# A change to a kernel

A Trainium2 kernel in Tile. Each change is traced through the code before it is run; then its result is given, and at the end why.

## The inputs

From the reference program:

~~~python
D_MODEL = 1024
BATCH = 1
SEQ = 512
DEPTH = 1
D_MIX = D_MODEL
D_CONF = D_MIX // 4
D_ATT = D_MIX // 4
D_SC = D_MIX // 4
D_POOL = D_MIX - D_CONF - D_ATT - D_SC
HEAD_DIM = 64
N_ATT_HEADS = D_ATT // HEAD_DIM
CONF_KERNEL = 31
SC_KERNEL = 3
POOL_WINDOWS = (2, 4, 8, 16)
N_POOL_GROUPS = len(POOL_WINDOWS)
POOL_GROUP_DIM = D_POOL // N_POOL_GROUPS
D_FF = 4 * D_MODEL
D_PLE = 256
Q_BLOCK = 128
EPS = 1e-6
SPLITS = (2 * D_CONF, D_ATT, D_ATT, D_ATT, N_ATT_HEADS, D_SC, D_SC, D_SC, D_POOL)
D_IN = sum(SPLITS)
SPLIT_IDX = tuple(int(s) for s in np.cumsum(SPLITS)[:-1])
HQ_A = 8
HKV_A = 2
DH_A = 64
WINDOW = 128
BLOCK_A = 128
H_B = 4
DK_B = 128
DV_B = 256
GK_RANK = 16
GATE_NORMALIZER = 16.0
CHUNK_B = 64
SUB_B = 16
D_FF_2 = 2816
CONV_W = 3
QA_W = HQ_A * DH_A
KVA_W = HKV_A * DH_A
QKB_W = H_B * DK_B
VB_W = H_B * DV_B
SPLITS_2 = (QA_W, KVA_W, KVA_W, QKB_W, QKB_W, VB_W, VB_W, GK_RANK, D_MODEL, D_MODEL)
_drawn_inputs = setup_inputs
def setup_inputs(seed=0):
    out = dict(first_inputs(seed))
    for name, value in second_inputs(seed + 1).items():
        if name != "x":
            out[name + "_2"] = value
    return out
def setup_inputs(seed=0):
    import zlib
    import numpy as np
    out = dict(_drawn_inputs(seed))
    spreads = {}
    factors = {'b_forget': 8.0,
     'conf_ln_g': 3.285,
     'conf_ln_b': 8.0,
     'pool_scale': 2.877,
     'g_ple_pre': 5.432,
     'ln_mix_g_2': 3.074,
     'q_norm_g_2': 8.0,
     'k_norm_g_2': 8.0,
     'sinks_2': 200.0,
     'b_gk_2': 7.726,
     'gla_norm_g_2': 7.176,
     'ln_ffn_g_2': 2.71,
     'conv_b_2': 8.0}
    for name, (base, spread) in spreads.items():
        noise = np.random.default_rng([zlib.crc32(name.encode()), seed]).standard_normal(out[name].shape)
        drawn = base * np.exp(spread * noise) if base else spread * noise
        out[name] = jnp.asarray(drawn.astype(out[name].dtype))
    for name, factor in factors.items():
        out[name] = (out[name] * factor).astype(out[name].dtype)
    return out
~~~

## The kernel

This version passes the check below. Parts that the changes do not touch are left out, as marked.

~~~python
import itertools
from contextlib import ExitStack
import numpy as np
import concourse.bacc as bacc
import concourse.bass as bass
import concourse.tile as tile
from concourse import mybir
from concourse.bass_utils import run_bass_kernel_spmd
F32 = mybir.dt.float32
F32R = mybir.dt.float32r
BF16 = mybir.dt.bfloat16
U8 = mybir.dt.uint8
# ... lines 13 to 15 left out
AX = mybir.AxisListType
P = 128
S = 512
D = 1024
KT = D // P
NB = S // P
# ... lines 22 to 29 left out
HCUT = (0, 11, 22, 32)
LEVELS = (64, 32, 16, 8, 4, 2, 1)
Z1 = dict(conf_a=0, conf_b=256, q=512, k=768, v=1024, f=1280, sc_h=1284, sc_b=1540, sc_c=1796, pool=2052)
Z2 = dict(qa=0, ka=512, va=640, qb=768, kb=1280, vb=1792, rb=2816, gk=3840, ga=3856, gb=4880)
_PRM = [
    ("g_mix_post", 8), ("g_mlp_pre", 8), ("g_mlp_post", 8), ("g_ple_pre", 8), ("g_ple_post", 8),
    ("g_mix_pre", 8), ("conf_dw", 2 * CONF_KERNEL), ("conf_ln_g", 2), ("conf_ln_b", 2), ("w_sc", 6),
    ("pool_scale", 2), ("b_forget", 4), ("pool_inv", 2), ("pool_cnt", 32),
# ... lines 38 to 48 left out
def weight_plan():
    plan = []
    def chunk(name, blocks, pool=False):
        plan.append((name, blocks, pool))
    def kouter(name, tiles, ks, per=2, pool=0):
        for n, i in enumerate(range(0, len(ks), per)):
            chunk(name, [(k, c) for k in ks[i : i + per] for c in tiles], pool and n % pool == pool - 1)
    def mtile(name, c, ks, per=8, pool=False):
        for i in range(0, len(ks), per):
            chunk(name, [(k, c) for k in ks[i : i + per]], pool)
    k8 = list(range(8))
    z = Z1
# ... lines 61 to 68 stand in the diff
            mtile("w_in", _range(z[n] + t * P), k8, pool=n != "sc_h")
    for t in range(2):
        mtile("w_in", _range(z["pool"] + t * P), k8, pool=t == 0)
    chunk("w_conf_pw", [(k, _range(m * P)) for m in range(2) for k in range(2)])
    kouter("w_out", [_range(m * P) for m in range(4)], [4, 5, 6, 7, 2, 3, 0, 1])
    for m in range(4, 8):
# ... lines 75 to 79 left out
    kouter("w_up", [_range(i * P) for i in range(4)], k8, pool=2)
# ... lines 81 to 86 left out
    kouter("w_ple_gate", [_range(i * P) for i in range(4)], k8, pool=2)
# ... lines 88 to 90 left out
    kouter("w_in_2", [_range(z["qa"] + j * 64, 64) + _range(z["qa"] + (4 + j) * 64, 64) for j in range(4)], k8, pool=2)
    mtile("w_in_2", _range(z["ka"]), k8)
    kouter("w_in_2", [_range(z["gk"], 16) + _range(z["va"]) + _range(z["vb"], 256)], k8)
    def head(h):
# ... lines 95 to 97 left out
        mtile("w_in_2", _range(z["qb"] + h * P), k8)
        mtile("w_in_2", _range(z["kb"] + h * P), k8)
# ... lines 100 to 116 left out
    kouter("w_out_2", [_range(i * P) for i in range(4)], k8)
    for m in range(4, 8):
        mtile("w_out_2", _range(m * P), k8)
    kouter("w_ffn_in_2", [_range(0), _range(D_FF_2), _range(P), _range(D_FF_2 + P)], k8)
# ... lines 121 to 138 left out
        self.bd, self.parts = bd, []
        self.a = None
    def add(self, src, scale=1.0, last=False, eng=None, first=False):
        bd = self.bd
        if self.a is None:
            self.a = bd.sp.tile([P, S], F32, tag="acc", name=bd.name("acc"), bufs=2)
            self.parts.append(self.a)
            if first:
                bd.nc.gpsimd.tensor_tensor(self.a, src, src, ALU.mult)
            else:
                bd.nc.scalar.activation(self.a, src, AF.Square, scale=scale)
            return
        q = bd.sp.tile([P, S], F32, tag="sq", name=bd.name("sq"), bufs=2)
        bd.nc.scalar.activation(q, src, AF.Square, scale=scale)
        if last:
            self.parts.append(q)
        else:
            (eng or bd.nc.vector).tensor_tensor(self.a, self.a, q, ALU.add)
class Builder:
    def __init__(self, tc, A, ctx):
        self.tc, self.nc, self.A, self.ctx = tc, tc.nc, A, ctx
# ... lines 160 to 162 left out
        self.sp = ctx.enter_context(tc.tile_pool(name="sp", bufs=1))
# ... lines 164 to 166 left out
    def name(self, s):
        self.n += 1
        return f"{s}_{self.n}"
    def load_consts(self):
# ... lines 171 to 181 left out
        self.ident, self.ucat, self.bsel = cf[:, 0:128], cf[:, 128:256], cf[:, 256:258]
        self.ones = c.tile([P, P], F32, name="ones")
# ... lines 184 to 188 left out
    def load_more_consts(self):
# ... lines 190 to 192 left out
        self.identb = c.tile([P, P], BF16, name="identb")
        nc.vector.tensor_copy(self.identb, self.ident)
        self.cmask = c.tile([P, P], BF16, name="cmask")
# ... lines 196 to 206 left out
        self.hlg = c.tile([P, 2], F32, name="hlg")
        nc.vector.tensor_scalar(self.hlg, self.p("conf_ln_g"), 0.5, None, ALU.mult)
        self.hlb = c.tile([P, 2], F32, name="hlb")
        nc.vector.tensor_scalar(self.hlb, self.p("conf_ln_b"), 0.5, None, ALU.mult)
# ... lines 211 to 216 left out
    def p(self, n, i=None, w=1):
        o, tot = PRM[n]
        if i is None:
            return self.prm[:, o : o + tot]
        return self.prm[:, o + i : o + i + w]
# ... lines 222 to 229 left out
    def _split(self, i):
# ... lines 231 to 235 left out
        with self.tc.high_priority():
            nc.scalar.activation(hi[:, :cols], raw[:, :cols], AF.Copy)
            eng = nc.gpsimd if PLAN[i][2] else nc.vector
            eng.tensor_tensor(lo[:, :cols], raw[:, :cols], hi[:, :cols].bitcast(F32), ALU.subtract)
        self.spl.append((hi, lo))
    def prefetch(self):
        while len(self.raws) < min(len(PLAN), self.wpos + LOAD_AHEAD):
            self._dma(len(self.raws))
        while len(self.spl) < min(len(PLAN), self.wpos + SPLIT_AHEAD):
            self._split(len(self.spl))
    def nextw(self, ahead=True):
        i = self.wpos
        self.wpos += 1
        if ahead:
            self.prefetch()
        while len(self.raws) <= i:
            self._dma(len(self.raws))
        while len(self.spl) <= i:
            self._split(len(self.spl))
        hi, lo = self.spl[i]
        out, c = [], 0
        for _, cols in PLAN[i][1]:
            out.append((hi[:, c : c + len(cols)], lo[:, c : c + len(cols)]))
            c += len(cols)
        return out
    def spawn(self, delay, gen):
        task = [self.clock + delay, gen]
        self.tasks.append(task)
        return task
    def tick(self, us):
        self.clock += us
        for task in list(self.tasks):
            if task[0] <= self.clock:
                self._step(task)
    def _step(self, task):
        d = next(task[1], None)
        if d is None:
            self.tasks.remove(task)
        else:
            task[0] = self.clock + d
    def finish(self, task):
        while task in self.tasks:
            self._step(task)
    def mm3(self, ps, w, x, first, last, **kw):
        mm = self.nc.tensor.matmul
        (wh, wl), (xh, xl) = w, x
        mm(ps, wl, xh, start=first, stop=False, **kw)
        mm(ps, wh, xh, start=False, stop=False, **kw)
        mm(ps, wh, xl, start=False, stop=last, **kw)
    def mm3_tok(self, ps, x, w, first, last):
        mm = self.nc.tensor.matmul
        (wh, wl), (xh, xl) = w, x
        mm(ps, xh, wl, start=first, stop=False)
        mm(ps, xh, wh, start=False, stop=False)
# ... lines 290 to 296 stand in the diff
        for i in range(0, len(ks), per):
# ... lines 298 to 303 stand in the diff
                        mm(pss[m], w[a * nm + m][0], xh, start=True, stop=False)
                    for m in range(nm):
                        mm(pss[m], w[a * nm + m][1], xh, start=False, stop=False)
                else:
                    for m in range(nm):
                        wh, wl = w[a * nm + m]
                        mm(pss[m], wl, xh, start=False, stop=False)
                        mm(pss[m], wh, xh, start=False, stop=False)
                self.tick(nm * 0.43)
                for m in range(nm):
                    wh, wl = w[a * nm + m]
                    mm(pss[m], wh, xl, start=False, stop=last)
                self.tick(nm * 0.215)
        return pss
    def mtile(self, xs, ks=range(8), per=8, ps=None):
        ps = self.mmps() if ps is None else ps
        ks = list(ks)
        for i in range(0, len(ks), per):
            w = self.nextw()
            for a, k in enumerate(ks[i : i + per]):
                self.mm3(ps, w[a], xs[k], i + a == 0, i + a == len(ks) - 1)
                self.tick(0.645)
        return ps
    def split(self, src, hi, lo, scale=None):
        nc = self.nc
        h32 = hi.bitcast(F32)
        if scale is None:
            nc.scalar.activation(hi, src, AF.Copy)
            nc.vector.tensor_tensor(lo, src, h32, ALU.subtract)
        else:
            nc.scalar.activation(hi, src, AF.Copy if isinstance(scale, float) else AF.Identity, scale=scale)
            nc.vector.scalar_tensor_tensor(lo, src, scale, h32, ALU.mult, ALU.subtract)
    def rsqrt(self, r, src, scale, between=lambda: None):
        V = self.nc.vector
        w = src.shape[1]
        x, t = (self.sp.tile([P, w], F32, tag=f"nr{i}{w}", name=self.name("nr"), bufs=2) for i in "xt")
        V.tensor_scalar(x, src, scale, EPS, ALU.mult, ALU.add)
# ... lines 341 to 348 left out
    def rstd_tok(self, parts, scale, sel=None, n=1, tag="rc", ptag="aux", sqrt=False):
        nc = self.nc
        sel = self.ones[:, :1] if sel is None else sel
        ps = self.aux("st", ptag)
        for i, a in enumerate(parts):
            for b in range(NB):
                self.mm(
                    ps[:, b * n : (b + 1) * n], a[:, b * P : (b + 1) * P], sel, start=(i == 0 and b == 0),
                    stop=(i == len(parts) - 1), skip_group_check=True,
                )
        r = self.sp.tile([P, NB * n], F32, tag=tag, name=self.name(tag), bufs=3)
        if sqrt:
            nc.scalar.activation(r, ps[:, : NB * n], AF.Sqrt, bias=self.eps, scale=scale)
            nc.vector.reciprocal(r, r)
        else:
            self.rsqrt(r, ps[:, : NB * n], scale)
        return r
    def diag(self, r, s):
        V = self.nc.vector
# ... lines 368 to 370 left out
        V.tensor_tensor(rl, r, rh.bitcast(F32), ALU.subtract)
        idb = self.ident.rearrange("p (o k) -> p o k", o=1).to_broadcast([P, n, P])
# ... lines 373 to 378 left out
    def bcast(self, r, ptag="aux"):
        ps = self.aux("bc", ptag)
        self.dgs()
        dg = self.dgh.bitcast(F32)
        idb = self.ident.rearrange("p (o k) -> p o k", o=1).to_broadcast([P, 2, P])
        for i in range(2):
            s = slice(i * 256, i * 256 + 256)
            rb = r[:, 2 * i : 2 * i + 2].rearrange("p (b o) -> p b o", o=1).to_broadcast([P, 2, P])
            self.nc.vector.tensor_tensor(dg[:, s].rearrange("p (b k) -> p b k", b=2), idb, rb, ALU.mult)
            self.mm(ps[:, s], self.ones, dg[:, s], start=True, stop=True)
        return ps
    def bcast_later(self, r, ptag, delay):
        self.dgs()
        self.diag(r, slice(0, S))
        yield delay
        ps = self.aux("bc", ptag)
        self.bcast_mm(ps, slice(0, S))
        return ps
    def dgs(self):
        self.dgh, self.dgl = (self.sp.tile([P, S], F32R, tag="dg" + i, name=self.name("dg"), bufs=1) for i in "hl")
    def to_sb(self, ps):
        R = self.sp.tile([P, S], F32, tag="rst", name=self.name("R"), bufs=1)
        self.nc.scalar.activation(R, ps, AF.Copy)
        return R
    def rchain(self, sq, scale, ptag="aux", sqrt=False):
# ... lines 404 to 409 stand in the diff
        hi = pool.tile([P, S], F32R, tag=tag + "h", name=self.name(tag + "h"), bufs=bufs)
        lo = pool.tile([P, S], F32R, tag=tag + "l", name=self.name(tag + "l"), bufs=bufs)
        return hi, lo
    def psum_phase(self, ctx, name, **tags):
        self.banks, self.cycle = {}, itertools.cycle(["mm"])
        for tag, bufs in tags.items():
            pool = self.tc.tile_pool(name=name + tag, bufs=bufs, space=bass.MemoryType.PSUM, reuse_waits="tile")
            self.banks[tag] = ctx.enter_context(pool)
    def aux(self, what, tag="aux"):
        return self.banks[tag].tile([P, S], F32, tag=tag, name=self.name(what))
    def mmps(self):
        return self.aux("mm", next(self.cycle))
    def post_norm(self, sq, mg, gpost, gpre, spill=None, fill=None):
        nc = self.nc
        sq2 = self.sumsq()
        xs = []
        V, SC = nc.vector, nc.scalar
        E = mybir.EngineType
        with self.tc.manual_schedule(engines={E.DVE, E.Activation, E.PE}):
            fill = fill() if fill else iter(())
            ev = [next(fill, None)]
            r = self.rstd_tok(sq.parts, 1.0 / D, ptag="sw", sqrt=True)
            ev.append(next(fill, None))
            R = self.bcast(r, "sw")
            ev += fill
            for m in range(8):
                if m < len(ev) and ev[m]:
                    ev[m]()
                V.scalar_tensor_tensor(mg[m], mg[m], gpost[:, m : m + 1], R, ALU.mult, ALU.mult)
                V.tensor_tensor(self.h[m], self.h[m], mg[m], ALU.add)
                hi, lo = self.pair(self.xp, "x", 8)
                xs.append((hi, lo))
                SC.activation(hi, self.h[m], AF.Identity, scale=self.p(gpre, m))
# ... lines 443 to 450 left out
    def lo_split(self, m, xs, gpre):
        hi, lo = xs[m]
        self.nc.vector.scalar_tensor_tensor(lo, self.h[m], self.p(gpre, m), hi.bitcast(F32), ALU.mult, ALU.subtract)
    def block1_mixer(self):
        nc, A = self.nc, self.A
        V, SC = nc.vector, nc.scalar
        hip = self.tc.high_priority
        with self.tc.tile_pool(name="m1", bufs=1) as pl, ExitStack() as ctx:
            self.psum_phase(ctx, "ps1", mm=4, lg=2, pt=1, aux=1)
            def t(tag, bufs, shape=None, dt=F32):
                return pl.tile(shape or [P, S], dt, tag=tag, name=self.name(tag), bufs=bufs)
            xs = []
            sq = self.sumsq()
            for k in range(8):
                hi, lo = self.pair(self.xp, "x", 8)
                self.split(self.h[k], hi, lo, self.p("g_mix_pre", k))
# ... lines 467 to 476 stand in the diff
                up = t("pad", 4, [P, S + 32])
                nc.gpsimd.memset(up[:, :30], 0.0)
                with hip():
                    V.tensor_tensor(th, pb, R, ALU.mult)
                    V.tensor_tensor(ga, pa, R, ALU.mult)
                SC.activation(th, th, AF.Tanh, scale=0.5)
                V.scalar_tensor_tensor(up[:, 30 : 30 + S], th, 1.0, ga, ALU.add, ALU.mult)
                conv.append(up)
            self.load_more_consts()
            wpool = t("wpool", 1, [P, 256])
            nc.sync.dma_start(wpool, A["wpool"])
            one256 = t("one256", 1, [P, P])
            V.memset(one256, 1.0 / 256.0)
            w = self.nextw() + self.nextw()
            vtok = t("vtok", 1, [P, NB, 256])
            lf = t("lf", 1, [P, NB, 4])
            for b in range(NB):
                ps = self.mmps()[:, :260]
# ... lines 495 to 558 stand in the diff
                with hip():
                    V.tensor_tensor(cs, pc, R, ALU.mult)
                V.tensor_tensor(cs, cs, R, ALU.mult)
                ph = self.mtile(xs)
                gp = t("pad", 4, [P, S + 32])
                nc.gpsimd.memset(gp[:, :2], 0.0)
                with hip():
                    V.tensor_tensor(gp[:, 2 : 2 + S], cs, ph, ALU.mult)
                pb = self.mtile(xs)
                y, bR = t("s", 4), t("s", 4)
                with hip():
                    V.tensor_tensor(bR, pb, R, ALU.mult)
                V.tensor_scalar(y, gp[:, 0:S], self.p("w_sc", 3 * i), None, ALU.mult)
                for j in (1, 2):
                    V.scalar_tensor_tensor(y, gp[:, j : j + S], self.p("w_sc", 3 * i + j), y, ALU.mult, ALU.add)
# ... lines 574 to 579 stand in the diff
                nc.gpsimd.memset(vp[:, :16], 0.0)
                with hip():
                    V.tensor_tensor(vp[:, 16 : 16 + S], pv, R, ALU.mult)
                s2 = t("pad2", 2, [P, S + 32])
                V.tensor_tensor(s2[:, 2 : 16 + S], vp[:, 2 : 16 + S], vp[:, 1 : 15 + S], ALU.add)
                s4 = t("pad2", 2, [P, S + 32])
                if i == 0:
                    V.tensor_tensor(s4[64:, 16 : 16 + S], s2[64:, 16 : 16 + S], s2[64:, 14 : 14 + S], ALU.add)
                    parts = ((0, s2), (64, s4))
                else:
# ... lines 590 to 594 left out
                    parts = ((0, s8), (64, s16))
                d = t("s", 4)
                hd = t("hd", 2, [P, 16])
                for o, s in parts:
                    V.scalar_tensor_tensor(
                        d[o : o + 64, :], s[o : o + 64, 16 : 16 + S], self.p("pool_inv", i)[o : o + 64],
                        vp[o : o + 64, 16 : 16 + S], ALU.mult, ALU.subtract,
# ... lines 602 to 611 stand in the diff
                u = t("cu", 2)
                V.tensor_scalar(u, up[:, 0:S], self.hconf[:, i * 31 : i * 31 + 1], None, ALU.mult)
# ... lines 614 to 646 stand in the diff
                SC.activation(mg[m], ps, AF.Copy)
# ... lines 648 to 654 stand in the diff
                evac(m, self.mtile(mix))
        return sq, mg
    def block1_mlp(self, sq, mg, spill):
        nc, A = self.nc, self.A
        V, SC = nc.vector, nc.scalar
        hip = self.tc.high_priority
        with self.tc.tile_pool(name="f1", bufs=1, reuse_waits="tile") as pl, ExitStack() as ctx:
            self.cycle = itertools.cycle(["mm"] * 4 + ["gl"] * 2)
            def t(tag, bufs, shape=None, dt=F32):
                return pl.tile(shape or [P, S], dt, tag=tag, name=self.name(tag), bufs=bufs)
            pe = []
            def ple_proj():
                p_ = self.nextw()
                w = self.nextw(False)
                for m in range(4):
                    ps = self.mmps()
                    for k in range(2):
                        self.mm3(ps, w[2 * m + k], p_[k], k == 0, k == 1)
                    e = t("pe", 8)
# ... lines 674 to 680 stand in the diff
                SC.activation(a, a, AF.Square)
                pr = self.pair(pl, "hid", HCUT[1])
                self.split(a, *pr)
                return pr
            hid = {}
            rt = self.spawn(19.0, self.rchain(sq, 1.0 / D, "sw", True))
            pss = self.kouter(4, xs)
            pss.append(self.mtile(xs))
            self.finish(rt)
            R = self.R
            sq = self.sumsq()
            for i, ps in enumerate(pss):
                hid[i] = up_evac(ps)
            for c in range(len(HCUT) - 1):
                ks = range(HCUT[c], HCUT[c + 1])
                for m in ks:
                    if m >= 5:
                        hid[m] = up_evac(self.mtile(xs))
                for m in range(8):
                    ps = self.mtile(hid, ks, 6)
                    if c == 0:
                        SC.activation(mg[m], ps, AF.Copy)
                    else:
                        V.tensor_tensor(mg[m], mg[m], ps, ALU.add)
                    if c == len(HCUT) - 2:
                        sq.add(mg[m], last=(m == 7))
            xs, sq = self.post_norm(sq, mg, self.p("g_mlp_post"), "g_ple_pre", fill=ple_proj)
            rt = self.spawn(19.0, self.rchain(sq, 1.0 / D, "sw", True))
            pss = self.kouter(4, xs)
            pss.append(self.mtile(xs))
            self.finish(rt)
            R = self.R
            sq = self.sumsq()
            def gate_evac(m, ps):
                a = t("s", 3)
                V.tensor_tensor(a, ps, R, ALU.mult)
                SC.activation(a, a, AF.Tanh, scale=0.5)
                V.scalar_tensor_tensor(pe[m], a, 1.0, pe[m], ALU.add, ALU.mult)
                sq.add(pe[m], 0.5, eng=nc.gpsimd)
            for m, ps in enumerate(pss):
                gate_evac(m, ps)
            gate_evac(5, self.mtile(xs))
            st, bc = self.aux("st", "sw"), self.aux("bc", "sw")
            self.dgs()
            r = self.sp.tile([P, NB], F32, tag="rc", name=self.name("rc"), bufs=3)
            parts = sq.parts + [self.sp.tile([P, S], F32, tag="sq", name=self.name("sq"), bufs=2) for _ in range(2)]
            def sums(i, hf):
                for b in (2 * hf, 2 * hf + 1):
                    self.mm(
                        st[:, b : b + 1], parts[i][:, b * P : (b + 1) * P], self.ones[:, :1], start=(i == 0 and b == 0),
                        stop=(i == 2), skip_group_check=True,
                    )
            def first_sums():
                sums(0, 0)
                sums(0, 1)
                yield from ()
# ... lines 737 to 772 left out
            last = [(self.mmps(), t("s", 3)) for m in (6, 7)]
# ... lines 774 to 779 left out
            task = self.spawn(1.3, chain(0))
# ... lines 781 to 795 left out
            def start(k, s):
                for m in range(4):
                    self.mm3(
                        zqp[m][:, s], w[4 * k + m], [x[:, s] for x in xs2[k]], k == 0 and s is ha, False,
                        skip_group_check=True,
# ... lines 801 to 805 left out
            task = self.spawn(0.0, chain(1))
# ... lines 807 to 821 left out
            sq = self.sumsq()
# ... lines 823 to 827 left out
            norm = self.spawn(7.0, self.rchain(sq, 1.0 / D, "gl"))
# ... lines 829 to 835 left out
    def block2_mixer(self, xs, norm, zqp, spill):
        nc, A = self.nc, self.A
        V, SC = nc.vector, nc.scalar
        hp = self.tc.high_priority
        with ExitStack() as ctx:
            pl = ctx.enter_context(self.tc.tile_pool(name="m2", bufs=1, reuse_waits="tile"))
            self.cycle = itertools.cycle(["mm"])
            gctx = ctx.enter_context(ExitStack())
            gl = gctx.enter_context(self.tc.tile_pool(name="m2g", bufs=1, reuse_waits="tile"))
            def t(tag, dt=F32):
                return (pl if tag in "wy" else gl).tile([P, S], dt, tag=tag, name=self.name(tag), bufs=BUFS2[tag])
            def g_(tag, bufs, shape, dt=F32):
                return gl.tile(shape, dt, tag=tag, name=self.name(tag), bufs=bufs)
            def tok_group(dst, n, per):
                pss = [self.mmps()[:, :n] for _ in range(NB)]
# ... lines 851 to 865 left out
            kps = self.mtile(xs, ps=self.aux("mm", "sw"))
            self.finish(norm)
            rc, R = self.rc, self.R
# ... lines 869 to 906 left out
            def log_gates():
# ... lines 908 to 912 left out
                l1 = [t("gt") for _ in range(4)]
# ... lines 914 to 946 left out
            def gla_head(h, q, k, b, vh):
# ... lines 948 to 994 left out
                def transposed():
                    pt = self.aux("kt", "gl")
                    for c in range(NB - 1):
                        nc.tensor.transpose(pt[:, c * P : (c + 1) * P], ke[:, c * P : (c + 1) * P], self.ident)
                    SC.activation(kT[:, :384], pt[:, :384], AF.Copy)
# ... lines 1000 to 1023 left out
                sq = self.sumsq()
                for e in range(2):
                    po = self.aux("po", "gl")
# ... lines 1027 to 1052 left out
            def head_gate(h):
                for e in range(2):
                    ps = self.mtile(xs)
                    z_, th = t("gz"), t("y")
# ... lines 1057 to 1061 left out
            def swa_block(n):
                k0 = 128 if n == 0 else 0
                wd = 256 - k0
                pr = [t("w") for _ in range(4)]
                pts = [t("w") for _ in range(4)]
                for jj in range(2):
                    mx, nm, es, l = (g_(x, 2, [P, 4]) for x in ("mx", "nmx", "es", "l"))
# ... lines 1069 to 1080 left out
                    with hp():
# ... lines 1082 to 1087 left out
                        for j in (2 * jj, 2 * jj + 1):
                            for g in range(2):
                                i = 2 * (j % 2) + g
                                SC.activation(
                                    pr[j][:, g * 256 : g * 256 + wd], lgs[g][:, (j % 2) * 256 : (j % 2) * 256 + wd], AF.Exp,
                                    scale=rqs[:, i : i + 1], bias=nm[:, i : i + 1], accum_out=l[:, i : i + 1],
# ... lines 1094 to 1100 left out
                parts = (1,) if n == 0 else (0, 1)
                for part in parts:
                    for g in range(2):
                        pt = self.aux("pt", "sw")
# ... lines 1105 to 1110 left out
                po = self.aux("po", "sw")
# ... lines 1112 to 1147 left out
            for j in range(4):
                pr = (t("w", F32R), t("w", F32R))
# ... lines 1150 to 1165 left out
            mp = ctx.enter_context(self.tc.tile_pool(name="m2m", bufs=1, reuse_waits="tile"))
            hp2 = self.ctx.enter_context(self.tc.tile_pool(name="hp2", bufs=1, side="right", reuse_waits="tile"))
# ... lines 1168 to 1172 left out
            for i in range(8):
                pr = self.pair(self.xp, "x", 8) if i >= 2 else self.pair(mp, "yb", 2)
# ... lines 1175 to 1177 left out
            for m in range(8):
# ... lines 1179 to 1182 left out
                pr = self.pair(mp, "mr", 8)
                self.split(ga[m], *pr, 0.5)
                mr.append(pr)
            sq = self.sumsq()
            xs2 = []
            def evac(m, ps):
                V.tensor_tensor(self.h[m], self.h[m], ps, ALU.add)
                pr = self.pair(self.xp, "x", 8)
                self.split(self.h[m], *pr, self.p("ln_ffn_g", m))
                xs2.append(pr)
                sq.add(self.h[m], eng=nc.gpsimd)
            for m, ps in enumerate(self.kouter(4, mr)):
# ... lines 1195 to 1197 left out
        return xs2, sq
    def block2_ffn(self, xs, sq):
        nc, A = self.nc, self.A
        V, SC = nc.vector, nc.scalar
        with self.tc.tile_pool(name="f2", bufs=1, reuse_waits="tile") as pl, ExitStack() as ctx:
            self.psum_phase(ctx, "ps4", mm=7, aux=1)
            def t(tag, bufs, shape=None, dt=F32):
                return pl.tile(shape or [P, S], dt, tag=tag, name=self.name(tag), bufs=bufs)
            hid = []
            def evac(i, pa, pu):
                za = t("za", 2, [P, S + 2])
                nc.gpsimd.memset(za[:, :2], 0.0)
                V.tensor_tensor(za[:, 2:], pa, R, ALU.mult)
# ... lines 1211 to 1214 left out
                th = t("th", 2)
                SC.activation(th, c, AF.Tanh, scale=0.5)
                V.scalar_tensor_tensor(c, th, 1.0, c, ALU.add, ALU.mult)
                V.tensor_tensor(th, pu, R, ALU.mult)
                V.tensor_tensor(c, c, th, ALU.mult)
                pr = self.pair(pl, "hid", HT2 // 2 + 1)
                self.split(c, *pr, 0.5)
                hid.append(pr)
            norm = self.spawn(15.0, self.rchain(sq, 1.0 / D))
            pss = self.kouter(4, xs)
            self.finish(norm)
            R = self.R
            evac(0, pss[0], pss[1])
            evac(1, pss[2], pss[3])
            for half in range(2):
                ks = range(HT2 // 2 * half, HT2 // 2 * (half + 1))
                for i in ks:
# ... lines 1232 to 1235 left out
                for m in range(8):
                    ps = self.mtile(hid, ks, 6)
# ... lines 1238 to 1240 left out
BUFS2 = dict(w=16, ya=4, qk=4, b=4, at=2, gt=4, gz=2, y=8)
def build(tc, A):
    nc = tc.nc
    with ExitStack() as ctx:
        bd = Builder(tc, A, ctx)
        dr = ctx.enter_context(tc.tile_pool(name="dr", bufs=1, space=bass.MemoryType.DRAM))
# ... lines 1247 to 1252 stand in the diff
                h = hp.tile([P, S], F32, name=f"h{k}")
                nc.sync.dma_start(h, A["xT"][k])
                bd.h.append(h)
                bd._dma(k)
# ... lines 1257 to 1263 stand in the diff
        xs, sq = bd.block2_mixer(xs, norm, zqp, spill)
        psum.close()
        bd.block2_ffn(xs, sq)
        assert bd.wpos == len(PLAN)
def _layout(i):
    f = np.float32
    g = {k: np.asarray(v) for k, v in i.items()}
    W = {
# ... lines 1272 to 1275 left out
        "p": g["p"][0, 0].T, "w_branch_a_2": g["w_branch_a_2"][0].reshape(2, 4, 64, D).transpose(1, 0, 2, 3).reshape(512, D),
# ... lines 1277 to 1279 left out
    for (name, blocks, _), cols in zip(PLAN, CHUNK_COLS):
# ... lines 1281 to 1293 left out
    for n, w in enumerate(POOL_WINDOWS):
# ... lines 1295 to 1297 left out
    prm = dict(
        g_mix_post=tiles(g["g_mix_post"]), g_mlp_pre=tiles(g["g_mlp_pre"]), g_mlp_post=tiles(g["g_mlp_post"]),
        g_ple_pre=tiles(g["g_ple_pre"]), g_ple_post=tiles(g["g_ple_post"]), g_mix_pre=tiles(g["g_mix_pre"]),
        conf_dw=tiles(g["w_conf_dw"][0]), conf_ln_g=tiles(g["conf_ln_g"]), conf_ln_b=tiles(g["conf_ln_b"]),
        w_sc=tiles(g["w_sc"][0]), pool_scale=tiles(g["pool_scale"]), b_forget=rep(g["b_forget"][0]),
# ... lines 1303 to 1307 left out
    prm = np.concatenate([prm[n] for n, _ in _PRM], 1)
# ... lines 1309 to 1321 left out
    wpool = np.zeros((P, 256), f)
# ... lines 1323 to 1325 left out
    return dict(
        wst=wst, xT=np.ascontiguousarray(g["x"][0].T).reshape(8, P, S), prm=np.ascontiguousarray(prm, f), cf=cf, masks=masks,
        wpool=wpool, wgk=np.ascontiguousarray(g["w_gk_up_2"][0]),
# ... lines 1329 to 1338 left out
~~~

## The check

Each version is built for the chip and then run in the instruction-level simulator with its race detector on. The run must end, and the outputs must be finite and agree with the reference within bounds. A version can fail by a data race, a semaphore race, a deadlock, NaN or inf, wrong values, a read of memory that it has not written, or a refusal by the build. The simulator fills memory that was never written with NaN and refuses most reads of bytes that still belong to an earlier tile. Tile gives a tile its slot at its first write; tiles of one tag take their slots in the order in which the code first writes them, while other ready work may be reordered; a deadlock over slots is found when the kernel is built.

## Change 1, to the kernel above

~~~diff
--- before.py
+++ after.py
@@ -61,8 +61,8 @@
     kouter("w_in", [_range(z["conf_b"]), _range(z["conf_a"]), _range(z["conf_b"] + P), _range(z["conf_a"] + P)], k8, 1)
     for i in range(2):
         chunk("w_in", [(k, _range(z["v"], 260)) for k in range(4 * i, 4 * i + 4)])
-    for n in ("q", "k"):
-        for t in range(2):
+    for t in range(2):
+        for n in ("q", "k"):
             mtile("w_in", _range(z[n] + t * P), k8, pool=t == 0)
     for t in range(2):
         for n in ("sc_c", "sc_h", "sc_b"):
@@ -290,7 +290,7 @@
         mm(ps, xl, wh, start=False, stop=last)
     def mm(self, *a, **k):
         self.nc.tensor.matmul(*a, **k)
-    def kouter(self, nm, xs, ks=range(8), per=2):
+    def kouter(self, nm, xs, ks=range(8), per=2, before={}):
         pss = [self.mmps() for _ in range(nm)]
         ks = list(ks)
         mm = self.nc.tensor.matmul
@@ -298,6 +298,8 @@
             w = self.nextw()
             for a, k in enumerate(ks[i : i + per]):
                 first, last = i + a == 0, i + a == len(ks) - 1
+                for task in before.get(k, ()):
+                    self.finish(task)
                 xh, xl = xs[k]
                 if first:
                     for m in range(nm):
@@ -404,6 +406,10 @@
         self.rc = self.rstd_tok(sq.parts, scale, ptag=ptag, sqrt=sqrt)
         ps = yield from self.bcast_later(self.rc, ptag, 2.4 if sqrt else 3.8)
         self.R = self.to_sb(ps)
+    def wide(self):
+        return self.mgp.tile([P, NB, S], F32, tag="mg", name=self.name("mg"), bufs=2)
+    def mg_tiles(self):
+        return [x[:, i, :] for x in (self.wide(), self.wide()) for i in range(NB)]
     def sumsq(self):
         return SumSq(self)
     def pair(self, pool, tag, bufs):
@@ -467,10 +473,11 @@
                 xs.append((hi, lo))
             for k in range(8):
                 sq.add(self.h[k], first=True, eng=nc.gpsimd)
-            rc = self.rstd_tok(sq.parts, 1.0 / D)
-            R = self.to_sb(self.bcast(rc))
             mix = [None] * 8
+            norm = self.spawn(9.0, self.rchain(sq, 1.0 / D))
             pb0, pa0, pb1, pa1 = self.kouter(4, xs, per=1)
+            self.finish(norm)
+            rc, R = self.rc, self.R
             conv = []
             for i, (pb, pa) in enumerate(((pb0, pa0), (pb1, pa1))):
                 th, ga = t("s", 4), t("s", 4)
@@ -495,64 +502,100 @@
                 for k in range(8):
                     xh, xl = xs[k]
                     self.mm3_tok(ps, (xh[:, b * P : b * P + P], xl[:, b * P : b * P + P]), w[k], k == 0, k == 7)
+                    self.tick(0.33)
                 with hip():
                     SC.activation(vtok[:, b, :], ps[:, :256], AF.Identity, scale=rc[:, b : b + 1])
                     V.scalar_tensor_tensor(
                         lf[:, b, :], ps[:, 256:260], rc[:, b : b + 1], self.p("b_forget", 0, 4), ALU.mult, ALU.add
                     )
-            l1 = t("lf1", 1, [P, NB, 4])
-            SC.activation(l1, lf, AF.Abs)
-            SC.activation(l1, l1, AF.Exp, scale=-1.0)
-            SC.activation(l1, l1, AF.Ln, bias=1.0)
-            lfp = t("lfp", 1, [P, NB, P])
-            nc.gpsimd.memset(lfp, 0.0)
-            V.scalar_tensor_tensor(lfp[:, :, 0:128:32], lf, 0.0, l1, ALU.min, ALU.subtract)
-            psc = self.aux("psc")
-            for b in range(NB):
-                self.mm(psc[:, b * P : (b + 1) * P], lfp[:, b, :], self.ucat, start=(b == 0), stop=False, skip_group_check=True)
-                for b2 in range(b + 1, NB):
-                    self.mm(psc[:, b2 * P : (b2 + 1) * P], lfp[:, b, :], self.ones, start=False, stop=(b2 == NB - 1 and b == NB - 2), skip_group_check=True)
             qh = [t("u", 8, [65, S]) for _ in range(4)]
             kh = [t("u", 8, [65, S]) for _ in range(4)]
             for h in range(4):
                 nc.gpsimd.memset(qh[h][64:65, :], 8.0)
-                SC.activation(kh[h][64:65, :], psc[32 * h : 32 * h + 1, :], AF.Copy, scale=-1.0)
-            for dst in (qh, kh):
-                for i in range(2):
+            lfp = t("lfp", 1, [P, NB, P])
+            nc.gpsimd.memset(lfp, 0.0)
+            def forget():
+                l1 = t("lf1", 1, [P, NB, 4])
+                SC.activation(l1, lf, AF.Abs)
+                SC.activation(l1, l1, AF.Exp, scale=-1.0)
+                SC.activation(l1, l1, AF.Ln, bias=1.0)
+                V.scalar_tensor_tensor(lfp[:, :, 0:128:32], lf, 0.0, l1, ALU.min, ALU.subtract)
+                yield 6.0
+                psc = self.aux("psc")
+                for b in range(NB):
+                    self.mm(psc[:, b * P : (b + 1) * P], lfp[:, b, :], self.ucat, start=(b == 0), stop=False, skip_group_check=True)
+                    for b2 in range(b + 1, NB):
+                        self.mm(
+                            psc[:, b2 * P : (b2 + 1) * P], lfp[:, b, :], self.ones, start=False,
+                            stop=(b2 == NB - 1 and b == NB - 2), skip_group_check=True,
+                        )
+                for h in range(4):
+                    SC.activation(kh[h][64:65, :], psc[32 * h : 32 * h + 1, :], AF.Copy, scale=-1.0)
+                yield 2.0
+            ready = []
+            def attention():
+                yield from forget()
+                items = [(2 * hp + e, qb) for hp in range(2) for qb in range(NB) for e in range(2)]
+                prs, pTs = {}, {}
+                def logits(i):
+                    h, qb = items[i]
+                    n = (qb + 1) * P
+                    lg = self.aux("lg", "lg")
+                    self.mm(lg[:, :n], qh[h][:, qb * P : n], kh[h][:, :n], start=True, stop=False, skip_group_check=True)
+                    self.mm(lg[:, qb * P : n], self.identb, self.cmask, start=False, stop=True, skip_group_check=True)
+                    nm = t("nm", 4, [P, 4])
+                    pr = prs[i] = t("pr", 3)
+                    with hip():
+                        V.tensor_reduce(nm[:, 0:1], lg[:, :n], AX.X, ALU.max)
+                        V.tensor_scalar(nm[:, 1:2], nm[:, 0:1], -0.125, None, ALU.mult)
+                        SC.activation(pr[:, :n], lg[:, :n], AF.Exp, scale=0.125, bias=nm[:, 1:2], accum_out=nm[:, 2:3])
+                        V.reciprocal(nm[:, 3:4], nm[:, 2:3])
+                        V.tensor_scalar(pr[:, :n], pr[:, :n], nm[:, 3:4], None, ALU.mult)
+                def transposed(i):
+                    h, qb = items[i]
+                    n = (qb + 1) * P
+                    if qb == 0:
+                        pTs[h] = self.wide()
+                    pr = prs.pop(i)
+                    pt = self.aux("pt", "pt")
+                    for kb in range(qb + 1):
+                        nc.tensor.transpose(pt[:, kb * P : (kb + 1) * P], pr[:, kb * P : (kb + 1) * P], self.ident)
+                    with hip():
+                        SC.activation(
+                            pTs[h][:, : qb + 1, qb * P : n], pt[:, :n].rearrange("p (k q) -> p k q", k=qb + 1), AF.Copy
+                        )
+                while not ready:
+                    yield 1.0
+                logits(0)
+                logits(1)
+                for i, (h, qb) in enumerate(items):
+                    yield 3.0
+                    transposed(i)
+                    if i + 2 < len(items):
+                        while items[i + 2][0] // 2 >= len(ready):
+                            yield 1.0
+                        logits(i + 2)
+                    if i % 8 == 7:
+                        yield 1.5
+                        po = self.aux("po")
+                        for kb in range(NB):
+                            for e in range(2):
+                                hh = h - 1 + e
+                                self.mm(
+                                    po[64 * e : 64 * e + 64, kb * P :], vtok[:, kb, 64 * hh : 64 * hh + 64],
+                                    pTs[hh][:, kb, kb * P :], start=(kb == 0), stop=(kb == NB - 1), skip_group_check=True,
+                                )
+                        mix[2 + h // 2] = self.pair(self.xp, "x", 8)
+                        self.split(po, *mix[2 + h // 2])
+            att = self.spawn(0.0, attention())
+            self.tick(0.0)
+            for i in range(2):
+                for dst in (qh, kh):
                     ps = self.mtile(xs)
                     with hip():
                         V.tensor_tensor(dst[2 * i][:64, :], ps[:64, :], R[:64, :], ALU.mult)
                         V.tensor_tensor(dst[2 * i + 1][:64, :], ps[64:, :], R[64:, :], ALU.mult)
-            for hp in range(2):
-                po = self.aux("po")
-                for h in (2 * hp, 2 * hp + 1):
-                    pT = t("pT", 1, [P, NB, S])
-                    for qb in range(NB):
-                        n = (qb + 1) * P
-                        lg = self.aux("lg", "lg")
-                        self.mm(lg[:, :n], qh[h][:, qb * P : n], kh[h][:, :n], start=True, stop=False, skip_group_check=True)
-                        self.mm(lg[:, qb * P : n], self.identb, self.cmask, start=False, stop=True, skip_group_check=True)
-                        nm = t("nm", 4, [P, 4])
-                        V.tensor_reduce(nm[:, 0:1], lg[:, :n], AX.X, ALU.max)
-                        V.tensor_scalar(nm[:, 1:2], nm[:, 0:1], -0.125, None, ALU.mult)
-                        pr = t("pr", 3)
-                        SC.activation(pr[:, :n], lg[:, :n], AF.Exp, scale=0.125, bias=nm[:, 1:2], accum_out=nm[:, 2:3])
-                        V.reciprocal(nm[:, 3:4], nm[:, 2:3])
-                        V.tensor_scalar(pr[:, :n], pr[:, :n], nm[:, 3:4], None, ALU.mult)
-                        pt = self.aux("pt", "pt")
-                        for kb in range(qb + 1):
-                            nc.tensor.transpose(pt[:, kb * P : (kb + 1) * P], pr[:, kb * P : (kb + 1) * P], self.ident)
-                        SC.activation(
-                            pT[:, : qb + 1, qb * P : n], pt[:, :n].rearrange("p (k q) -> p k q", k=qb + 1), AF.Copy
-                        )
-                    o = 64 * (h % 2)
-                    for kb in range(NB):
-                        self.mm(
-                            po[o : o + 64, kb * P :], vtok[:, kb, 64 * h : 64 * h + 64], pT[:, kb, kb * P :],
-                            start=(kb == 0), stop=(kb == NB - 1), skip_group_check=True,
-                        )
-                mix[2 + hp] = self.pair(self.xp, "x", 8)
-                self.split(po, *mix[2 + hp])
+                ready.append(i)
             for i in range(2):
                 pc = self.mtile(xs)
                 cs = t("s", 4)
@@ -574,6 +617,7 @@
                 V.tensor_tensor(y, y, bR, ALU.mult)
                 mix[4 + i] = self.pair(pl, "mix", 4)
                 self.split(y, *mix[4 + i])
+            pooled = []
             for i in range(2):
                 pv = self.mtile(xs)
                 vp = t("pad", 4, [P, S + 32])
@@ -602,10 +646,13 @@
                     )
                     V.tensor_tensor(hd[o : o + 64, :], s[o : o + 64, 16:32], self.p("pool_cnt", 16 * i, 16)[o : o + 64], ALU.mult)
                     V.tensor_tensor(d[o : o + 64, :16], hd[o : o + 64, :], vp[o : o + 64, 16:32], ALU.subtract)
-                ps = self.mmps()
-                self.mm(ps, wpool[:, i * P : (i + 1) * P], d, start=True, stop=True)
-                mix[6 + i] = self.pair(pl, "mix", 4)
-                self.split(ps, *mix[6 + i], self.p("pool_scale", i))
+                def pool_out(i, d):
+                    ps = self.aux("pl")
+                    self.mm(ps, wpool[:, i * P : (i + 1) * P], d, start=True, stop=True)
+                    mix[6 + i] = self.pair(pl, "mix", 4)
+                    self.split(ps, *mix[6 + i], self.p("pool_scale", i))
+                    yield from ()
+                pooled.append(self.spawn(8.0, pool_out(i, d)))
             us = []
             for i in range(2):
                 up = conv[i]
@@ -614,33 +661,40 @@
                 for j in range(1, CONF_KERNEL):
                     V.scalar_tensor_tensor(u, up[:, j : j + S], self.hconf[:, i * 31 + j : i * 31 + j + 1], u, ALU.mult, ALU.add)
                 us.append(u)
-            pm = self.aux("pm", "lg")
-            for i in range(2):
-                self.mm(pm, one256, us[i], start=(i == 0), stop=(i == 1))
-            sq = self.sumsq()
-            for i in range(2):
-                V.tensor_tensor(us[i], us[i], pm, ALU.subtract)
-                sq.add(us[i], last=(i == 1))
-            Rc = self.bcast(self.rstd_tok(sq.parts, 1.0 / 256, ptag="lg"), "lg")
-            ys = []
-            for i in range(2):
-                u = us[i]
-                V.tensor_tensor(u, u, Rc, ALU.mult)
-                th = t("s", 4)
-                SC.activation(th, u, AF.Tanh, scale=self.hlg[:, i : i + 1], bias=self.hlb[:, i : i + 1])
-                V.tensor_scalar(u, u, self.p("conf_ln_g", i), self.p("conf_ln_b", i), ALU.mult, ALU.add)
-                V.scalar_tensor_tensor(th, th, 1.0, u, ALU.add, ALU.mult)
-                pr = (t("u", 8, dt=F32R), t("u", 8, dt=F32R))
-                self.split(th, *pr, 0.5)
-                ys.append(pr)
-            w = self.nextw()
-            for m in range(2):
-                ps = self.aux("pw", "lg")
-                for k in range(2):
-                    self.mm3(ps, w[2 * m + k], ys[k], k == 0, k == 1)
-                mix[m] = self.pair(self.xp, "x", 8)
-                self.split(ps, *mix[m])
-            mg = [self.mgp.tile([P, S], F32, tag="mg", name=self.name("mg"), bufs=8) for _ in range(8)]
+            def conformer():
+                pm = self.aux("pm", "lg")
+                for i in range(2):
+                    self.mm(pm, one256, us[i], start=(i == 0), stop=(i == 1))
+                sq = self.sumsq()
+                with hip():
+                    for i in range(2):
+                        V.tensor_tensor(us[i], us[i], pm, ALU.subtract)
+                        sq.add(us[i])
+                yield 4.0
+                r = self.rstd_tok(sq.parts, 1.0 / 256, ptag="lg")
+                Rc = yield from self.bcast_later(r, "lg", 3.8)
+                ys = []
+                with hip():
+                    for i in range(2):
+                        u = us[i]
+                        V.tensor_tensor(u, u, Rc, ALU.mult)
+                        th = t("s", 4)
+                        SC.activation(th, u, AF.Tanh, scale=self.hlg[:, i : i + 1], bias=self.hlb[:, i : i + 1])
+                        V.tensor_scalar(u, u, self.p("conf_ln_g", i), self.p("conf_ln_b", i), ALU.mult, ALU.add)
+                        V.scalar_tensor_tensor(th, th, 1.0, u, ALU.add, ALU.mult)
+                        pr = (t("u", 8, dt=F32R), t("u", 8, dt=F32R))
+                        self.split(th, *pr, 0.5)
+                        ys.append(pr)
+                yield 5.0
+                w = wpw
+                for m in range(2):
+                    ps = self.aux("pw", "lg")
+                    for k in range(2):
+                        self.mm3(ps, w[2 * m + k], ys[k], k == 0, k == 1)
+                    mix[m] = self.pair(self.xp, "x", 8)
+                    self.split(ps, *mix[m])
+            conf = self.spawn(0.0, conformer())
+            mg = self.mg_tiles()
             sq = self.sumsq()
             def evac(m, ps):
                 sq.add(ps, last=(m == 7))
@@ -648,7 +702,8 @@
                 if m == 4:
                     w = self.sp.tile([P, 1], F32, name="warm1")
                     SC.activation(w, mg[m][:, :1], AF.Sqrt, bias=self.eps, scale=0.0)
-            pss = self.kouter(4, mix, [4, 5, 6, 7, 2, 3, 0, 1])
+            wpw = self.nextw()
+            pss = self.kouter(4, mix, [4, 5, 6, 7, 2, 3, 0, 1], before={6: pooled, 2: [att], 0: [conf]})
             for m in range(4):
                 evac(m, pss[m])
             for m in range(4, 8):
@@ -674,7 +729,7 @@
                     pe.append(e)
                     yield lambda e=e, ps=ps: SC.activation(e, ps, AF.Copy)
             xs, sq = self.post_norm(sq, mg, self.p("g_mix_post"), "g_mlp_pre", fill=ple_proj)
-            mg = [self.mgp.tile([P, S], F32, tag="mg", name=self.name("mg"), bufs=8) for _ in range(8)]
+            mg = self.mg_tiles()
             def up_evac(ps):
                 a = t("s", 3)
                 V.scalar_tensor_tensor(a, ps, 0.0, R, ALU.max, ALU.mult)
@@ -1247,6 +1302,7 @@
         spill = [dr.tile([P, S], F32, name=f"spill{m}") for m in range(8)]
         bd.xp = ctx.enter_context(tc.tile_pool(name="xp", bufs=1))
         bd.load_consts()
+        ctx.enter_context(tc.manual_schedule(engines={mybir.EngineType.PE}))
         with tc.tile_pool(name="hp", bufs=1) as hp, tc.tile_pool(name="mgp", bufs=1) as bd.mgp:
             bd.h = []
             for k in range(8):
@@ -1257,7 +1313,6 @@
                 if k == 3:
                     nc.sync.dma_start(bd.cf, A["cf"])
             sq, mg = bd.block1_mixer()
-            ctx.enter_context(tc.manual_schedule(engines={mybir.EngineType.PE}))
             psum = ctx.enter_context(ExitStack())
             bd.psum_phase(psum, "ps2", mm=4, gl=2, sw=2)
             xs, norm, zqp = bd.block1_mlp(sq, mg, spill)
~~~

### Trace

1. The diff, in order.
 - `weight_plan`: the q and k chunks go from q0, q1, k0, k1 to q0, k0, q1, k1.
 - `kouter`: new `before` map that finishes tasks ahead of a given k.
 - `wide`/`mg_tiles`: tag "mg" becomes two [P, 4, 512] tiles instead of eight [P, 512].
 - First norm: becomes a task using `aux`, `dgh`/`dgl`, `rst`.
 - `forget`/`attention`: tasks over PSUM `aux`, `lg`, `pt`; tags u, pr, nm, x, mg. Tag pT disappears.
 - `pool_out` and `conformer`: tasks over `aux` and `lg`. `wpw` is taken before `kouter`.
 - Block 1 MLP: `mg_tiles()`.
 - `build`: PE manual schedule starts before `block1_mixer`.

2. Weight order. The plan emits `for t` then `for n in ("q", "k")`. The consumer runs `for i` then `for dst in (qh, kh)`, one `mtile` each: the same order. `w_conf_pw` precedes `w_out` in the plan, and `wpw = self.nextw()` precedes `kouter`. Does the body of `conformer` take a weight itself? No, `w = wpw`. Its first step needs a tick, and none lies between `spawn` and the assignment. The names bind.

3. First norm. Spawned at 9.0; `kouter` ticks 4*0.43 + 4*0.215 = 2.58 per k, 20.6 in all. The sums fall near 9 and the broadcast 3.8 later, both inside `kouter`, so `self.rc` and `self.R` are set before `pb*R`. Is any constant it reads loaded only in `load_more_consts`, which comes later? `ones` and `ident` are set in `load_consts`. The body of `bcast_mm` is left out, so its constant cannot be checked. The four `mm` banks are held until R exists, and R's PE work is issued before the next `mmps`, so no cycle.

4. Clock of attention, zero at its spawn. `forget` steps at 0, then at about 6.5 and 8.4. The q0/k0 `mtile`s end at 10.32 and `ready` becomes [0]; `logits(0)` and `logits(1)` follow near 11. Each item costs about 3.2: i=0 near 14, i=7 near 37, first `po` near 39, i=8 near 42, i=15 near 64.5, second `po` near 66.
 All `mtile(xs)` calls are 4 + 6 + 2 = 12, ending at 61.9.

5. Indices. `items` gives (0,0),(1,0),(0,1),(1,1)...; i=7 is head 1, so `hh = h - 1 + e` is 0, 1 and the result is `mix[2]`; i=15 is head 3, giving 2, 3 and `mix[3]`. `items[8][0] // 2` is 1, so `logits(8)` waits for `len(ready)` 2, reached at 20.6. For heads 0 and 1, rows 0..63 are written before `ready.append(0)`; row 64 of qh by memset and of kh in `forget`, both earlier in code.

6. Unwritten bytes in the P matrix? The copy writes `pTs[h][:, : qb + 1, qb * P : n]`; the read is `pTs[hh][:, kb, kb * P:]`, columns of blocks qb >= kb, each written with kb <= qb. `pr` is read over kb <= qb, inside `:n`. No NaN is read.

7. Accumulation in `po`. For kb=0 each e covers all 512 columns with start; e=0 writes partitions 0..63 and e=1 64..127. The Trainium skill's PSUM page says a first matmul clears the bank only on the quadrants it writes, so the interleaving of e inside kb does not clear the other group. `psc` keeps one start, at b=0, and later columns overwrite cleared bits or add.

8. Does `po` deadlock on x slots? Its split writes a ninth x pair, so it needs `xs[0]`, last read by the last pool `mtile` (56.8 to 61.9). `po` therefore holds the single `aux` bank from about 39 until then. Does PE meet another `aux` request before that read? `pool_out(0)` is spawned at 56.8 with delay 8.0, so it runs near 64.8; the second `po` near 66; `conformer` uses `lg`. With PE in program order every `aux` request follows the final reads of xs. The blocked split is on ACT, which is not under manual schedule, so other ready ACT work goes on. This nearly closes a cycle and does not.

9. Tag mg. Order of first writes: pTs[0], [1], [2], [3], then the two mg tiles. pTs[2] waits for the first `po` matmuls, issued before `transposed(8)`. The mg evacuation follows `kouter`, which finished `att` before k=2. In the MLP, new mg[0] needs old mg[0..3] released; `post_norm` consumes all eight into `h`, and the new writes come afterwards. Bytes are unchanged, 2*8 KiB against 8*2 KiB, and pT's 8 KiB leaves m1.

10. Other tags in the tail. "s" has 4 slots: d0, d1 wait for `pool_out`, leaving two for conformer's `th`. "u" has 8: the ys pairs take slots of qh and kh, whose last logits are issued at i=13, near 58, before the conformer begins near 63.6. "lg" has 2: pm, st, bc and pw are each evacuated by DVE or ACT work depending only on earlier PE work. "pr" 3 and "nm" 4 cover two items in flight. `dgs` has one slot per half; between conformer's `diag` and `bcast_mm` no other task calls `dgs`.

11. `before`. The order [4,5,6,7,2,3,0,1] finishes pooled ahead of `xs[6]`, att ahead of `xs[2]`, conf ahead of `xs[0]`; each check precedes `xh, xl = xs[k]`. mix[4] and mix[5] are set in straight code. The tasks take no `mm` bank, so `kouter` keeping all four is harmless. No generator calls `tick`, so none re-enters itself.

12. Weight slots. `wpw` is read on PE only when conf ends: steps near 63.6, 68.8, 74, then the finish before k=0. So `wpw` and the chunks for k 4,5 / 6,7 / 2,3 must all be split before it is released. If the slots were too few, the build would find a deadlock. The buffer counts are left out. Evidence on the printed side: `start(k, s)` in the passing code indexes `w[4 * k + m]` over several two-k chunks for the first half `ha`, which suggests several chunks held together. Left open, leaning safe.

13. PE manual schedule. With PE in code order, each wait seen (attention on softmax, pm on the conv chain, pool on d) depends on earlier PE work only. ACT, DVE and PE sharing of banks is whole-tile dataflow that Tile orders, so no race appears. GpSimd's new work is memsets in SBUF, and every PSUM reader is ACT or DVE.

14. Weighing. No certain fault. The riskiest new access is the split of the first `po` into x slots still held by xs, closed by `pooled.append(self.spawn(8.0, pool_out(i, d)))`, which puts the next `aux` request after the last xs read. The residual risks are the unseen split-slot count (deadlock) and the unseen constant in `bcast_mm`. The forecast is a pass.

Verdict before the run: it passes the check (chance of passing: 77 in 100).

### Result

The version passed the check.

## Why change 1 passed

A near version read memory that it had not written, or went out of bounds:

~~~text
RuntimeError: Attempt to read data for sbuf tensor u_57_552 (id: 115) accessed memory that's partially uninitialized
~~~

From that version to this one:

~~~diff
--- before.py
+++ after.py
@@ -565,4 +565,6 @@
                             pTs[h][:, : qb + 1, qb * P : n], pt[:, :n].rearrange("p (k q) -> p k q", k=qb + 1), AF.Copy
                         )
+                while not ready:
+                    yield 1.0
                 logits(0)
                 logits(1)
@@ -670,8 +672,8 @@
                         sq.add(us[i])
                 yield 4.0
+                r = self.rstd_tok(sq.parts, 1.0 / 256, ptag="lg")
+                Rc = yield from self.bcast_later(r, "lg", 3.8)
+                ys = []
                 with hip():
-                    r = self.rstd_tok(sq.parts, 1.0 / 256, ptag="lg")
-                    Rc = yield from self.bcast_later(r, "lg", 3.8)
-                    ys = []
                     for i in range(2):
                         u = us[i]
~~~

The easiest place to break is the first `logits(0)`, which reads `kh[h][:, :n]` over all 65 rows. Row 64 comes from `forget`, but rows 0 to 63 are written only after the k `mtile`.

The task clock does not know this. `forget` starts at 0. Its `yield 6.0` is met at tick 6.45, and its `yield 2.0` falls due at 8.45 and is met at 9.03. The q0 and k0 `mtile`s end at 10.32, and the k evacuation is written after that. Only `while not ready:` holds the logits back: `ready.append(i)` stands after both evacuations, so the first logits come at 11.61. For heads 2 and 3 the test against `len(ready)` does the same.

The near version lacks the loop, so its logits would be emitted at 9.03, ahead of the k write. The message fits: a "u" tile, "partially uninitialized", row 64 filled and the rest not. Which `qh` or `kh` tile it is, the message does not say; likely a `kh`. The other "u" tiles, conformer's `pr`, are named far later than 57, so the moved `rstd_tok` lines are likely not the cause.

The rule comes from the code and the message: dataflow follows emission order, so a read emitted before its write has no producer to wait for.

On a chip. No chip run of this version is shown, and a pass in the simulator leaves that open.

The trace in hindsight. The forecast was right. Step 5 decided it: rows 0 to 63 are written before `ready.append(0)`; step 4 has the logits following `ready`.

Step 4 is false in three times. "6.5 and 8.4": the second falls due at 8.45 and is stepped at 9.03. "i=15 near 64.5": i=14 runs at 61.92, so i=15 is due at 64.92 and meets the `kouter` tick at 66.22. "second `po` near 66": due at 67.72, it is stepped at 68.80. Step 8 repeats "the second `po` near 66". Its "so it runs near 64.8" for `pool_out(0)` is early too: due at 64.76, it is stepped at the `kouter` tick at 66.22. Its conclusion stands, since 66.22 and 68.80 are still after the last xs read.

Step 14 ranked the x slots as riskiest, not the early logits.

Steps 3 and 12 rested on left-out lines, and step 12 on a guess about slot counts. The pass settles both doubts for the checker.

To carry over. When straight code becomes a task stepped by an estimated clock, compute when each step is emitted against the emission of the writes it reads, and look for an explicit flag set after those writes rather than trusting the delay.
